# A change to a kernel

A Trainium2 kernel in Tile. Each change is traced through the code before it is run; then its result is given, and at the end why.

## The inputs

From the reference program:

~~~python
D_MODEL = 1024
BATCH = 1
SEQ = 1024
DEPTH = 1
DEC_BATCH = 8
DEC_SEQ = 4
PAST_LEN = 8192
PAGE_SIZE = 128
D_MIX = D_MODEL
D_SSD = D_MIX // 2
SSD_HEAD_DIM = 64
SSD_HEADS = D_SSD // SSD_HEAD_DIM
SSD_GROUPS = 2
SSD_STATE = 128
SSD_CONV_W = 4
SSD_CHUNK = 128
SSD_CONV_DIM = D_SSD + 2 * SSD_GROUPS * SSD_STATE
D_S5 = D_MIX - D_SSD
S5_CH = 16
S5_GROUPS = D_S5 // S5_CH
S5_STATE = 64
S5_DT_MIN = 0.001
S5_DT_MAX = 0.1
SSD_DT_MIN = 0.001
SSD_DT_MAX = 0.1
D_FF = -(-8 * D_MODEL // (3 * 256)) * 256
IN_PROJ = D_SSD + SSD_CONV_DIM + SSD_HEADS + D_S5
N_ADA = 6
EPS = 1e-6
kernel_name = "hymba_ssd_s5_adaln_decode_step"
~~~

The reference program's inputs, by name, type and shape:

~~~text
x_prompt: float32 [1, 1024, 1024]
x_sample: float32 [8, 4, 1024]
c_prompt: float32 [1, 1024]
c_sample: float32 [8, 1024]
state_ssd: float32 [1, 8, 8, 64, 128]
state_conv: float32 [1, 8, 3, 1024]
state_s5_re: float32 [1, 8, 32, 64]
state_s5_im: float32 [1, 8, 32, 64]
w_ada: float32 [1, 1024, 6144]
b_ada: float32 [1, 6144]
norm1_g: float32 [1, 1024]
w_in: float32 [1, 1024, 2056]
conv_w: float32 [1, 4, 1024]
conv_b: float32 [1, 1024]
ssd_dt_bias: float32 [1, 8]
ssd_A_log: float32 [1, 8]
ssd_D: float32 [1, 8]
ssd_norm_g: float32 [1, 512]
s5_A_re: float32 [1, 32, 64]
s5_A_im: float32 [1, 32, 64]
s5_log_step: float32 [1, 32]
s5_B_re: float32 [1, 32, 64, 16]
s5_B_im: float32 [1, 32, 64, 16]
s5_C_re: float32 [1, 32, 16, 64]
s5_C_im: float32 [1, 32, 16, 64]
s5_D: float32 [1, 512]
w_glu: float32 [1, 512, 512]
b_glu: float32 [1, 512]
w_out: float32 [1, 1024, 1024]
norm2_g: float32 [1, 1024]
w_ffn_gate: float32 [1, 1024, 2816]
w_ffn_up: float32 [1, 1024, 2816]
w_ffn_down: float32 [1, 2816, 1024]
w_ada_f: float32 [1024, 2048]
b_ada_f: float32 [2048]
normf_g: float32 [1024]
~~~

## The kernel

This version passes the check below. Parts that the changes do not touch are left out, as marked.

~~~python
import numpy as np
import concourse.bass as bass
from concourse import mybir
F32 = mybir.dt.float32
F32R = mybir.dt.float32r
I32 = mybir.dt.int32
AF = mybir.ActivationFunctionType
ALU = mybir.AluOpType
# ... lines 9 to 16 stand in the diff
               ("mgt", 128), ("dmask", 16), ("same", 8), ("scmask", 64)):
    CST[_n] = (_o, _w)
    _o += _w
    if _n == "msgt":
        CST1 = _o
# ... lines 22 to 34 left out
MAN = {mybir.EngineType.PE}
MAN0 = {mybir.EngineType.PE, mybir.EngineType.DVE, mybir.EngineType.Activation, mybir.EngineType.Pool}
def build(tc, nc, A, O):
    V, S, G, T, SY = nc.vector, nc.scalar, nc.gpsimd, nc.tensor, nc.sync
    mult, add, sub = ALU.mult, ALU.add, ALU.subtract
    uid = [0]
    def nm(p):
        uid[0] += 1
        return f"{p}_{uid[0]}"
    stack = []
    def pool(name, side="left", **k):
        p = tc.tile_pool(name=name, bufs=k.pop("bufs", 1), side=side, **k)
        h = p.__enter__()
        stack.append((name, p))
        return h
    def close(name):
        for i in range(len(stack) - 1, -1, -1):
            if stack[i][0] == name:
                stack.pop(i)[1].__exit__(None, None, None)
                return
    cp = pool("const")
    st = pool("stream")
    ub = pool("ub")
# ... lines 58 to 65 left out
    drp = pool("dram", space=DRAM)
# ... lines 67 to 69 left out
    def dma(o, i):
        if anchor[0] is None:
            return SY.dma_start(o, i)
        with tc.issue_after(anchor[0].ins):
            return SY.dma_start(o, i)
    def tl(p, shape, tag, dt=F32, bufs=1):
        return p.tile(shape, dt, tag=tag, name=nm(tag), bufs=bufs)
    def ps(shape=(128, 512)):
        return phase["pool"].tile(list(shape), F32, tag="ps", name=nm("ps"), bufs=phase["ps"])
    def psm():
        return phase["pool"].tile([128, 512], F32, tag="mm", name=nm("mm"), bufs=phase["mm"])
    def tt(e, o, a, b, op):
        e.tensor_tensor(o, a, b, op)
    def ts(o, a, s1, s2=None, o0=mult, o1=add, e=None):
        if s2 is None:
            (e or V).tensor_scalar(o, a, s1, None, o0)
        else:
            (e or V).tensor_scalar(o, a, s1, s2, o0, o1)
    def stt(o, a, s, b, o0, o1):
        V.scalar_tensor_tensor(o, a, s, b, o0, o1)
    def act(o, a, f, bias=0.0, scale=1.0):
        S.activation(o, a, f, bias=bias, scale=scale)
    def mm(o, l, r, start=True, stop=True):
        T.matmul(o, l, r, start=start, stop=stop)
# ... lines 94 to 97 left out
    C = {n: cst[:, o:o + w] if o < CST1 else cst2[:, o - CST1:o - CST1 + w] for n, (o, w) in CST.items()}
    P = {n: par[:, o:o + w] if o < PAR1 else par2[:, o - PAR1:o - PAR1 + w] for n, (o, w) in PAR.items()}
    ones = tl(cp, [128, 128], "ones")
    V.memset(ones, 1.0)
    ident = C["ident"]
    c1 = tl(cp, [128, 64], "c1")
    cs = tl(cp, [128, 8, 32], "cs")
    mod = tl(cp, [128, 64, 9], "mod")
    def raw_tile():
        return tl(st, [128, 2048], "raw", bufs=2)
    def split_h(raw, h, e, to=None):
        hi, lo = to or [tl(st, [128, 1024], t, F32R, bufs=2) for t in ("wh", "wl")]
        r = raw[:, 1024 * h:1024 * h + 1024]
        act(hi, r, AF.Copy)
        tt(e, lo, r, hi.bitcast(F32), sub)
        return hi, lo
    def split_w(raw, lo_eng):
        return [split_h(raw, h, lo_eng[h] if type(lo_eng) is tuple else lo_eng) for h in range(2)]
    def pair(src, lo_eng=G):
        raw = raw_tile()
        dma(raw, src)
        return split_w(raw, lo_eng)
    def group(o, wk, rk, mid=None):
        n = len(wk)
        for s in range(3):
            for k in range(n):
                if mid and n * s + k in mid:
                    mid[n * s + k]()
                w = wk[k][1 if s == 2 else 0]
                r = rk[k][1 if s == 1 else 0]
                mm(o, w, r, start=(s == 0 and k == 0), stop=(s == 2 and k == n - 1))
    def ada_load(m0, n, p, tag, bufs):
        raw = tl(p, [128, 1024 * n], tag, bufs=bufs).rearrange("p (k c) -> p k c", k=8)
        ld = dma(raw, A["w_ada"][m0 // 2].rearrange("p (k c) -> p k c", c=256)[:, :, 128 * (m0 % 2):128 * (m0 % 2 + n)])
        return raw, ld
    def ada_mm(raw, n, pt="pa"):
        pa = pap.tile([128, 512], F32, tag=pt, name=nm("pa"), bufs=1)
# ... lines 135 to 152 left out
    def ada(m0, n, p, tag, bufs, pt="pa"):
        raw, ld = ada_load(m0, n, p, tag, bufs)
        ada_fin(m0, n, *ada_mm(raw, n, pt))
        return ld
    ada_next = [16]
    def ada_more(n):
        for _ in range(n):
            if ada_next[0] < 64:
                ada(ada_next[0], 1, st, "arw", 1)
                ada_next[0] += 1
    ada_raw = [None]
    ada_open = [None]
    def ada_a():
        m = ada_next[0]
        if ada_raw[0] is not None:
            ada_open[0] = (m, 1) + ada_mm(ada_raw[0], 1)
            m = ada_next[0] = m + 1
        ada_raw[0] = ada_load(m, 1, st, "arw", 1)[0] if m < 64 else None
    def ada_b():
        ada_fin(*ada_open[0])
# ... lines 173 to 182 stand in the diff
        if table:
            act(t, ms, AF.Sqrt)
            V.reciprocal(y, t)
        else:
            V.tensor_scalar(it, ms.bitcast(I32), 1, None, ALU.logical_shift_right)
            yield
            V.tensor_scalar(it, it, -1, 0x5F3759DF, mult, add)
            yield
        for r in (2,) if table else range(3):
# ... lines 192 to 197 left out
    def root_table(src):
        dm = tl(cp, [128, 1], "dm")
        act(dm, src, AF.Square)
        act(dm, dm, AF.Sqrt)
    def nbt(pt="nb"):
        return pap.tile([128, 512], F32, tag=pt, name=nm("nb"), bufs=1)
    def rstd(accs, w, pt, table=False):
        p1, rs, n, steps = rstd_steps(accs, w, pt, table)
        for _ in steps:
            pass
        return p1, rs, n
    def rstd_steps(accs, w, pt, table=False):
        p1 = nbt(pt)
# ... lines 211 to 215 left out
        rs = tl(cp, [128, 4], "rs", bufs=2)[:, 0:n]
        return p1, rs, n, rsqrt_steps(rs, p1[:, 384:384 + 2 * n].rearrange("p (c z) -> p c z", z=2)[:, :, 0], n,
                                      1.0 / 1024, table)
    def spread(p1, rs, n):
        for c in range(n):
            mm(p1[:, 128 * c:128 * c + 128], rs[:, c:c + 1].to_broadcast([128, 128]), ident)
        return p1
    def norm_mod(b, k, d, x, rstd, ia, ib, w):
        wp = w if b < 2 else 256
        stt(d[:, 0:wp], x[:, 0:wp], mod[:, ia + k, 0:1], rstd[:, 0:wp], mult, mult)
        if b == 2:
            a = mod[:, ia + k, 1:9].unsqueeze(2).to_broadcast([128, 8, 4])
            bb = mod[:, ib + k, 1:9].unsqueeze(2).to_broadcast([128, 8, 4])
            dv = d[:, 256:288].rearrange("p (b l) -> p b l", l=4)
# ... lines 230 to 232 left out
    def bias_hl(b, k, d, ib, hi, lo, w, full, e):
        wp = w if b < 2 else 256
# ... lines 235 to 242 left out
    def sq_acc(acc, src, w, first, e, p=None, bufs=2):
# ... lines 244 to 251 left out
    def ub_tiles(b):
        w = BL[b][1]
        return (tl(ub, [128, 8, w], f"uh{b}", F32R), tl(ub, [128, 8, w], f"ul{b}", F32R))
# ... lines 255 to 260 left out
        raw = tl(xp, [128, 2048], "araw", bufs=3).rearrange("p (k c) -> p k c", k=8)
# ... lines 262 to 268 left out
        c0, w = BL[b]
# ... lines 270 to 303 left out
        c0, w = BL[b]
# ... lines 305 to 308 left out
        wp = BL[b][1] if b < 2 else 256
# ... lines 310 to 322 left out
    og = {}
    def u_mm(b, k):
        w = BL[b][1]
        for hh, p in ((0, 0), (0, 2), (1, 0), (1, 2), (0, 1), (1, 1)):
# ... lines 327 to 335 left out
        c0, w = BL[b]
# ... lines 337 to 347 left out
        rs = tl(cp, [128, 9], "rs", bufs=2)[:, 0:3 * n]
# ... lines 349 to 356 left out
        rb = tl(xp, [128, w], f"rb{b}")
        act(rb, PQ[b][:, 0:w], AF.Copy)
        RB.append(rb)
        og[1, b] = ps()
    def warm(n):
        for _ in range(n):
            mm(og[0, 2][:, 0:128], ones, ones)
    def wk8(w):
        return [(w[0][:, 128 * k:128 * k + 128], w[1][:, 128 * k:128 * k + 128]) for k in range(8)]
# ... lines 366 to 371 left out
    U = [ub_tiles(b) for b in range(3)]
    dtraw = tl(cp, [128, 9, 8], "dtraw")
    with tc.manual_schedule(engines=MAN0):
# ... lines 375 to 387 left out
        rs = stat_r(0, 2)
# ... lines 389 to 422 left out
        rs = stat_r(2, 1)
# ... lines 424 to 463 left out
    og = [og[hh, b] for hh in range(2) for b in range(3)]
    ws = pair(A["w_in"][1], V)
# ... lines 466 to 485 left out
    tmp = tl(st, [128, 1024], "arw")
# ... lines 487 to 514 left out
    p1 = nbt("pa")
# ... lines 516 to 529 left out
    ta, tb, tn = s16("ta"), s16("tb"), s16("tn")
# ... lines 531 to 547 left out
    step, mag, th = s16("step"), s16("mag"), s16("th")
# ... lines 549 to 585 left out
    def cmul(e, ore, oim, ar, ai, br, bi, t1, t2, conj=False):
# ... lines 587 to 655 left out
        t0 = 4 * q
# ... lines 657 to 689 left out
        for g2 in range(2):
# ... lines 691 to 696 left out
        ks = tl(s5, [128, 240], "ks")
# ... lines 698 to 719 left out
        t0 = 4 * q
# ... lines 721 to 735 left out
        t1, t2 = tl(s5, sq3, "tp1"), tl(s5, sq3, "tp2")
        g2 = tl(s5, [128, 2, 4, 128], "g2", bufs=2)
# ... lines 738 to 815 left out
        for b, (c0, wd) in enumerate(BL):
# ... lines 817 to 831 left out
    ws = pair(A["w_in"][2], G)
# ... lines 833 to 842 left out
    for i in range(4):
        ws = pair(A["w_in"][4 + i], G)
        for h in range(2):
            xst = conv_tile((4, 5, 6, 7, 0, 1, 2, 3)[2 * i + h], ws[h])
            ada_more(2)
    dma(O["convp"], convp)
    dma(O["convs"], convs)
    close("s5")
# ... lines 851 to 859 stand in the diff
    def z_unit(h, b):
        c0, wd = BL[b]
        o = in_group(ws[h], b)
        act(yT[:, 2 + h, c0:c0 + wd], o[:, 0:wd], AF.Copy)
    ST = {}
    def ct(c, shape, tag, bufs):
        if c == 8:
            return tl(sd, shape, tag + "8")
        return tl(sd, shape, tag, bufs=bufs)
# ... lines 869 to 888 left out
    def ssd_a(c):
# ... lines 890 to 911 left out
        rows = [slice(0, n)] if c < 8 else [slice(32 * j, 32 * j + 32) for j in range(4)]
# ... lines 913 to 1014 left out
    def smp_state(q, js):
# ... lines 1016 to 1018 left out
        for g in range(2):
            for j in js:
                r = slice(32 * j, 32 * j + 32)
                mm(pst[j][:, 256 * g:256 * g + 256], Bm[r, g],
                   s["Xd"][r, 4 * g:4 * g + 4].rearrange("p h q -> p (h q)"))
        for j in js:
# ... lines 1025 to 1051 stand in the diff
    ts(bg2, P["b_glu"], 0.5)
# ... lines 1053 to 1073 stand in the diff
            for i in range(2):
                sq_acc(acc, yT[:, 2 * g + i, c0:c0 + w], w, i == 0, V)
            GN[b].append(acc)
    def gn_stat(b):
        p1 = nbt()
        for g in range(2):
            for c in range(3):
                i = 6 * g + 2 * c
                mm(p1[:, 384 + i:385 + i], GN[b][g][:, 128 * c:128 * c + 128], ones[:, 0:1])
        rs = tl(gl, [128, 6], "grs", bufs=2)
# ... lines 1084 to 1102 stand in the diff
    PG, PV = [G] * 4, [G, V, G, V]
    with tc.manual_schedule(engines=MAN):
        ada_a()
        glu_load(0)
        z_unit(0, 0)
# ... lines 1108 to 1114 left out
        dma(yT[:, 0:2, :], zd.rearrange("m p t -> p m t"))
        smp_load(0)
        ssd_a(1)
        h = ssd_b(0, None)
        ssd_a(8)
        smp_out(0)
# ... lines 1121 to 1126 stand in the diff
        glu_in(0)
        ssd_yd(8)
        h = ssd_b(1, h)
        ssd_a(2)
        ssd_r(3, PV)
        glu_in(1)
        ada_a()
        ada_b()
# ... lines 1135 to 1168 left out
        gn_out(0, 0)
        h = ssd_b(5, h)
        gn_sq(1)
        glus(wg, 2)
        gn_out(0, 1)
        glus(wg, 2)
        ada_a()
        ssd_a(7)
# ... lines 1177 to 1192 stand in the diff
    ada_more(40 - ada_next[0])
    close("sd")
# ... lines 1195 to 1494 stand in the diff
            s5p=(128, 2, 16), s5s=(128, 2, 16, 8))
def pack(I):
    f = np.float32
    I = {k: np.asarray(v) for k, v in I.items()}
    A = {}
    x = np.concatenate([I["x_prompt"][0], I["x_sample"].reshape(32, 1024)], 0)
    A["xT"] = x.T.reshape(8, 128, 1056)
    wa = np.concatenate([I["w_ada"][0], I["w_ada_f"]], 1)
    A["w_ada"] = wa.reshape(8, 128, 32, 256).transpose(2, 1, 0, 3).reshape(32, 128, 2048)
    def tiles(w, kt):
        n = w.shape[1] // 128
        t = w.reshape(kt, 128, n, 128).transpose(2, 1, 0, 3).reshape(n, 128, kt * 128)
        return t
    def pairs(t):
        n = t.shape[0] // 2
        return t.reshape(n, 2, 128, t.shape[2]).transpose(0, 2, 1, 3).reshape(n, 128, -1)
    wi = I["w_in"][0]
    wt = np.concatenate([wi[:, 1544:2056], wi[:, 0:512], wi[:, 1024:1536], wi[:, 512:1024]], 1)
    A["w_in"] = pairs(tiles(wt, 8))
    wd = np.zeros((1024, 32), f)
# ... lines 1515 to 1529 stand in the diff
        a = a.reshape(16, 2, 64, *r)
        return np.moveaxis(a, 0, 2).reshape(128, 16, *r)
    A["s5bc"] = np.stack([gp(I["s5_B_re"][0]), gp(I["s5_B_im"][0]),
                          gp(I["s5_C_re"][0].transpose(0, 2, 1)), gp(I["s5_C_im"][0].transpose(0, 2, 1))], 1)
    A["s5v"] = np.concatenate([gp(I["s5_A_re"][0]), gp(I["s5_A_im"][0]),
                               gp(np.broadcast_to(I["s5_log_step"][0][:, None], (32, 64)))], 1)
    def col(v):
        return v.reshape(-1, 128).T
# ... lines 1538 to 1577 left out
def unpack(R):
    y = R["yT"].reshape(1024, 1056).T
    yp = np.ascontiguousarray(y[:1024]).reshape(1, 1024, 1024)
# ... lines 1581 to 1592 left out
    return tuple(np.ascontiguousarray(a) for a in o)
def kernel(**inputs):
# ... lines 1595 to 1599 left out
    A = {n: nc.dram_tensor(n, a.shape, F32, kind="ExternalInput").ap() for n, a in arrays.items()}
    O = {n: nc.dram_tensor(n, s, F32, kind="ExternalOutput").ap() for n, s in OUTS.items()}
# ... lines 1602 to 1605 left out
~~~

## The check

Each version is built for the chip and then run in the instruction-level simulator with its race detector on. The run must end, and the outputs must be finite and agree with the reference within bounds. A version can fail by a data race, a semaphore race, a deadlock, NaN or inf, wrong values, a read of memory that it has not written, or a refusal by the build. The simulator fills memory that was never written with NaN and refuses most reads of bytes that still belong to an earlier tile. Tile gives a tile its slot at its first write; tiles of one tag take their slots in the order in which the code first writes them, while other ready work may be reordered; a deadlock over slots is found when the kernel is built.

## Change 1, to the kernel above

~~~diff
--- before.py
+++ after.py
@@ -9,8 +9,8 @@
 PSUM = bass.MemoryType.PSUM
 DRAM = bass.MemoryType.DRAM
 BL = ((0, 384), (384, 384), (768, 288))
-NF = 22
-GROUPS = (4, 4, 4, 3, 3, 4)
+NB = 264
+NP = 11
 CST = {}
 _o = 0
 for _n, _w in (("ident", 128), ("mle", 128), ("sel", 9), ("smq", 2), ("msle", 32), ("msgt", 32),
@@ -173,10 +173,10 @@
     def rsqrt(o, ssq, n, scale, table=False):
         for _ in rsqrt_steps(o, ssq, n, scale, table):
             pass
-    def rsqrt_steps(o, ssq, n, scale, table=False):
-        ms = tl(cp, [128, 9], "rq_m", bufs=2)[:, 0:n]
-        t = tl(cp, [128, 9], "rq_t", bufs=2)[:, 0:n]
-        it = tl(cp, [128, 9], "rq_i", I32, bufs=2)[:, 0:n]
+    def rsqrt_steps(o, ssq, n, scale, table=False, rows=128):
+        ms = tl(cp, [128, 9], "rq_m", bufs=2)[0:rows, 0:n]
+        t = tl(cp, [128, 9], "rq_t", bufs=2)[0:rows, 0:n]
+        it = tl(cp, [128, 9], "rq_i", I32, bufs=2)[0:rows, 0:n]
         ts(ms, ssq, scale, 1e-6, mult, add)
         yield
         y = it.bitcast(F32)
@@ -851,9 +851,9 @@
     close("s5c")
     close("cv")
     psum_phase("2", 2, 4)
-    yp = pool("yp")
+    yp = pool("yp", side="right")
     yT = tl(yp, [128, 4, 1056], "yT")
-    gl = pool("gl")
+    gl = pool("gl", side="right")
     sd = pool("sd", side="right")
     xadv = xad.rearrange("m p t -> p m t")
     ws = pair(A["w_in"][3], G)
@@ -1025,27 +1025,29 @@
             hb = HS.pop(4 * q + j)
             tt(V, hb, hb, pst[j], add)
             dma(O["ssds"][4 * q + j], hb)
-    MX = [ub_tiles(b) for b in range(3)]
-    def natural(gq, b):
-        n = 48 if b < 2 else 32
-        return gq[:, :, 8 + 48 * b:8 + 48 * b + n].rearrange("p i n -> p n i")
+    MXT = {}
+    def mix_tiles():
+        close("ub")
+        mxp = pool("mx")
+        for h in range(2):
+            for k in range(8):
+                for n in range(2):
+                    MXT[h, k, n] = tl(mxp, [128, 528], f"m{h}{k}{n}", F32R)
+        return mxp
+    def mx(h, k, b):
+        return MXT[h, k, b // 2][:, NB * (b % 2):NB * (b % 2) + NB]
     def glu_load(q):
         GQ[q] = tl(gl, [128, 8, 136], "gq")
         dma(GQ[q], ygd[128 * q:128 * q + 128])
     GQ = {}
     def glu_in(q):
         gq = GQ.pop(q)
-        for b in range(3):
-            wp = 384 if b < 2 else 256
-            mh, ml_ = MX[b]
-            parts = [(natural(gq, b), slice(0, wp), 8)]
-            if b == 2:
-                parts.append((gq[:, 0:4, 0:8].rearrange("p l n -> p n l"), slice(256, 288), 4))
-            for src, sl, r in parts:
-                hi = mh[:, q, sl].rearrange("p (n r) -> p n r", r=r)
-                lo = ml_[:, q, sl].rearrange("p (n r) -> p n r", r=r)
-                act(hi, src, AF.Copy)
-                tt(G, lo, src, hi.bitcast(F32), sub)
+        for n, c0, c1, part in ((0, 0, 528, gq[:, :, 8:74]), (1, 0, 496, gq[:, :, 74:136]),
+                                (1, 496, 528, gq[:, 0:4, 0:8])):
+            src = part.rearrange("p i n -> p n i")
+            hi, lo = (MXT[h, q, n][:, c0:c1].rearrange("p (n r) -> p n r", r=src.shape[2]) for h in range(2))
+            act(hi, src, AF.Copy)
+            tt(G, lo, src, hi.bitcast(F32), sub)
         if q < 3:
             glu_load(q + 1)
     bg2 = tl(cp, [128, 4], "bg2")
@@ -1053,21 +1055,20 @@
     def glu_unit(wg, m, b):
         wv = [(wg[m // 2][0][:, 512 * (m % 2) + 128 * k:512 * (m % 2) + 128 * k + 128],
                wg[m // 2][1][:, 512 * (m % 2) + 128 * k:512 * (m % 2) + 128 * k + 128]) for k in range(4)]
-        c0, w = BL[b]
-        mh, ml_ = MX[b]
+        w = NB
         o = psm()
-        group(o[:, 0:w], wv, [(mh[:, k, :], ml_[:, k, :]) for k in range(4)])
+        group(o[:, 0:w], wv, [(mx(0, k, b), mx(1, k, b)) for k in range(4)])
         sg = tl(gl, [128, 384], "sg", bufs=2)[:, 0:w]
         act(sg, o[:, 0:w], AF.Tanh, bias=bg2[:, m:m + 1], scale=0.5)
         act(sg, sg, AF.Copy, 0.5, 0.5)
         gf = tl(gl, [128, 384], "gf", bufs=2)[:, 0:w]
-        tt(V, gf, mh[:, m, :].bitcast(F32), ml_[:, m, :].bitcast(F32), add)
+        tt(V, gf, mx(0, m, b).bitcast(F32), mx(1, m, b).bitcast(F32), add)
         tt(V, gf, gf, sg, mult)
-        act(mh[:, 4 + m, :], gf, AF.Copy)
-        tt(G, ml_[:, 4 + m, :], gf, mh[:, 4 + m, :].bitcast(F32), sub)
+        act(mx(0, 4 + m, b), gf, AF.Copy)
+        tt(G, mx(1, 4 + m, b), gf, mx(0, 4 + m, b).bitcast(F32), sub)
     GN = {}
     def gn_sq(b):
-        c0, w = BL[b]
+        c0, w = NB * b, NB
         GN[b] = []
         for g in range(2):
             acc = tl(gl, [128, 384], "gac", bufs=2)
@@ -1084,19 +1085,19 @@
         rsqrt(rs, p1[:, 384:396].rearrange("p (c z) -> p c z", z=2)[:, :, 0], 6, 1.0 / 256)
         GN[b] = rs
     def gn_out(b, g):
-        c0, w = BL[b]
-        mh, ml_ = MX[b]
+        c0, w = NB * b, NB
         rs = GN[b]
         pb = nbt()
         for c in range(3):
-            mm(pb[:, 128 * c:128 * c + 128], rs[:, 3 * g + c:3 * g + c + 1].to_broadcast([128, 128]), ident)
+            n = min(128, w - 128 * c)
+            mm(pb[:, 128 * c:128 * c + n], rs[:, 3 * g + c:3 * g + c + 1].to_broadcast([128, 128]), ident[:, 0:n])
         for i in range(2):
             m = 2 * g + i
             gf = tl(gl, [128, 384], "gf", bufs=2)[:, 0:w]
             stt(gf, yT[:, m, c0:c0 + w], P["norm_g"][:, m:m + 1], pb[:, 0:w], mult, mult)
-            act(mh[:, m, :], gf, AF.Copy)
-            tt(G, ml_[:, m, :], gf, mh[:, m, :].bitcast(F32), sub)
-    GU = [(m, b) for b in range(3) for m in range(4)]
+            act(mx(0, m, b), gf, AF.Copy)
+            tt(G, mx(1, m, b), gf, mx(0, m, b).bitcast(F32), sub)
+    GU = [(m, b) for b in range(4) for m in range(4)]
     def glus(wg, n):
         for _ in range(n):
             glu_unit(wg, *GU.pop(0))
@@ -1121,6 +1122,7 @@
         z_unit(1, 1)
         ssd_r(2, PV)
         z_unit(1, 2)
+        mxp = mix_tiles()
         wg = pair(A["w_glu"])
         act(yT[:, 2:4, :], yT[:, 2:4, :], AF.Silu)
         y_gate(0, HS.pop("Ec"))
@@ -1177,16 +1179,22 @@
         gn_stat(1)
         ada_b()
         h = ssd_b(6, h)
+        gn_sq(2)
         ada_a()
         glus(wg, 4)
         ada_b()
         h = ssd_b(7, h)
+        gn_sq(3)
+        gn_stat(2)
         gn_out(1, 1)
         gn_out(1, 0)
-    gn_sq(2)
-    gn_stat(2)
-    gn_out(2, 0)
-    gn_out(2, 1)
+        glus(wg, 2)
+        gn_stat(3)
+        gn_out(2, 0)
+        gn_out(2, 1)
+        glus(wg, 2)
+        gn_out(3, 0)
+        gn_out(3, 1)
     dma(O["ssdp"], h)
     ada_next[0] += 1
     ada_fin(ada_next[0] - 1, 1, *ada_mm(ada_raw[0], 1))
@@ -1195,300 +1203,393 @@
     close("gl")
     close("yp")
     psum_phase("3", 6, 0)
-    x2p = pool("x2", side="right")
-    x2 = tl(x2p, [128, 8, 1056], "x2")
-    acc2 = [tl(x2p, [128, 384], "acc2", bufs=4) for b in range(3)]
-    def residual(o, m, b, ig, c0=None, w=None):
-        if c0 is None:
-            c0, w = BL[b]
-        wp = w if b < 2 else 256
-        d = x2[:, m, c0:c0 + wp]
-        stt(d, o[:, 0:wp], mod[:, ig + m, 0:1], d, mult, add)
-        if b == 2:
-            tmp = tl(x2p, [128, 8, 4], "rtmp", bufs=2)
-            tt(V, tmp, o[:, 256:288].rearrange("p (b l) -> p b l", l=4),
-               mod[:, ig + m, 1:9].unsqueeze(2).to_broadcast([128, 8, 4]), mult)
-            ds_ = x2[:, m, 1024:1056].rearrange("p (b l) -> p b l", l=4)
+    vb0 = pool("vb0")
+    x2p1 = pool("x2p1")
+    x2p0 = pool("x2p0")
+    hpA = pool("hpA", side="right")
+    x2 = [tl(p, [128, 8, 528], "x2") for p in (x2p0, x2p1)]
+    acc2 = [tl(x2p1, [128, NB], f"acc{b}") for b in range(4)]
+    x2d = drp.tile([128, 8, 1056], F32, tag="x2d", name="x2d")
+    hd = {(p, n): drp.tile([128, NB * NP], F32, tag=f"hd{p}{n}", name=f"hd{p}{n}") for p in range(1, 8) for n in range(2)}
+    wd = [drp.tile([4, 128, 128 * NP], F32, tag=f"wd{q}", name=f"wd{q}") for q in range(4)]
+    def residual(o, m, b):
+        n, c0 = b // 2, NB * (b % 2)
+        wp = NB if b < 3 else 232
+        d = x2[n][:, m, c0:c0 + wp]
+        stt(d, o[:, 0:wp], mod[:, 16 + m, 0:1], d, mult, add)
+        if b == 3:
+            tmp = tl(x2p1, [128, 8, 4], "rtmp", bufs=2)
+            tt(V, tmp, o[:, 232:264].rearrange("p (b l) -> p b l", l=4),
+               mod[:, 16 + m, 1:9].unsqueeze(2).to_broadcast([128, 8, 4]), mult)
+            ds_ = x2[1][:, m, 496:528].rearrange("p (b l) -> p b l", l=4)
             tt(V, ds_, ds_, tmp, add)
-    def out_group(w, m, b):
-        c0, wd = BL[b]
+    def square(acc, src, first):
+        if first:
+            act(acc, src, AF.Square)
+        else:
+            sq = tl(cp, [128, 384], "sq", bufs=2)[:, 0:NB]
+            act(sq, src, AF.Square)
+            tt(V, acc, acc, sq, add)
+    def out_group(w, m, b, mid=None):
         o = psm()
-        group(o[:, 0:wd], wk8(w), [(MX[b][0][:, k, :], MX[b][1][:, k, :]) for k in range(8)])
-        residual(o, m, b, 16)
-        sq_acc(acc2[b], x2[:, m, c0:c0 + wd], wd, m == 0, V)
-    hp = pool("hp")
-    VV = []
-    def norm2_a(b, k):
-        c0, w = BL[b]
-        if k % 2 == 0:
-            N2[b, k // 2] = tl(hp, [128, 1056], ("hh", "hl")[k // 2 % 2], F32, bufs=5)
-        t = N2[b, k // 2][:, 384 * (k % 2):384 * (k % 2) + w]
-        norm_mod(b, k, t, x2[:, k, c0:c0 + w], Q[b], 32, 24, w)
-    def norm2(b, k):
-        c0, w = BL[b]
-        if k == 0:
-            VV.append(ub_tiles(b))
-        for j in range(k + 2 if k else 0, min(k + 2, 7) + 1):
-            norm2_a(b, j)
-        t = N2[b, k // 2][:, 384 * (k % 2):384 * (k % 2) + w]
-        bias_hl(b, k, t, 24, VV[b][0][:, k, :], VV[b][1][:, k, :], w, b == 2 or k % 4 != 3, G)
-    def gate_mm(w, b, mid=None):
-        o = psm()
-        group(o[:, 0:BL[b][1]], wk8(w), [(VV[b][0][:, k, :], VV[b][1][:, k, :]) for k in range(8)], mid)
-        return o
-    def gated(og, ou, hh_, hl_, b):
-        c0, w = BL[b]
-        sg = tl(hp, [128, 384], "sgt", bufs=2)[:, 0:w]
-        act(sg, og[:, 0:w], AF.Silu)
-        tt(V, sg, sg, ou[:, 0:w], mult)
-        act(hh_[:, c0:c0 + w], sg, AF.Copy)
-        tt(V, hl_[:, c0:c0 + w], sg, hh_[:, c0:c0 + w].bitcast(F32), sub)
-    N2 = {}
-    Q = [None] * 3
+        group(o[:, 0:NB], wk8(w), [(mx(0, k, b), mx(1, k, b)) for k in range(8)], mid)
+        residual(o, m, b)
+        n = b // 2
+        square(acc2[b], x2[n][:, m, NB * (b % 2):NB * (b % 2) + NB], m == 0)
+        if b % 2:
+            dma(x2d[:, m, 528 * n:528 * n + 528], x2[n][:, m, :])
+    def stat(accs, p1, i, table):
+        for e, acc in enumerate(accs):
+            for c in range(3):
+                q = i + 6 * e + 2 * c
+                mm(p1[0:88, q:q + 1], acc[:, 88 * c:88 * c + 88], ones[:, 0:1])
+        n = 3 * len(accs)
+        rs = tl(cp, [128, 9], "rs", bufs=2)[0:88, 0:n]
+        return rs, rsqrt_steps(rs, p1[0:88, i:i + 2 * n].rearrange("p (c z) -> p c z", z=2)[:, :, 0], n, 1.0 / 1024, table, 88)
+    def flat(rs, e, pb):
+        for c in range(3):
+            mm(pb[:, 88 * c:88 * c + 88], rs[:, 3 * e + c:3 * e + c + 1].to_broadcast([88, 128]), ident[0:88, 0:88])
+    PL = [[(mxp, f"m{h}{k}{n}") for k in range(8) for h in range(2)] for n in range(2)]
+    PL[0] = [(vb0, f"v{i}") for i in range(12)] + PL[0]
+    PLACE = {}
+    VF = [{}, {}]
+    def place(at, dt=F32R):
+        return at[0].tile([128, 2, NB], dt, tag=at[1], name=nm(at[1]), bufs=1)
+    def norm2(n, rb):
+        x = x2[n]
+        wp = 528 if n == 0 else 496
+        for kh in range(2):
+            for e in range(2):
+                d = x[:, 4 * kh:4 * kh + 4, NB * e:NB * e + NB]
+                tt(V, d, d, rb[e][:, 0:NB].unsqueeze(1).to_broadcast([128, 4, NB]), mult)
+            for k in range(4 * kh, 4 * kh + 4):
+                d = x[:, k, 0:wp]
+                if k % 2:
+                    act(d, d, AF.Identity, bias=mod[:, 24 + k, 0:1], scale=mod[:, 32 + k, 0:1])
+                else:
+                    ts(d, d, mod[:, 32 + k, 0:1], mod[:, 24 + k, 0:1])
+            if n:
+                dv = x[:, 4 * kh:4 * kh + 4, 496:528].rearrange("p k (b l) -> p k b l", l=4)
+                for q, op in ((32, mult), (24, add)):
+                    tt(V, dv, dv, mod[:, q + 4 * kh:q + 4 * kh + 4, 1:9].unsqueeze(3).to_broadcast([128, 4, 8, 4]), op)
+        b11, b12, b21, b22 = (x[:, 4 * kh:4 * kh + 4, NB * e:NB * e + NB] for kh in range(2) for e in range(2))
+        def form(p, src, e):
+            PLACE[n, p] = PL[n][0:4]
+            del PL[n][0:4]
+            VF[n][p] = []
+            for h in range(2):
+                s = src[:, 2 * h:2 * h + 2]
+                hi, lo = (place(PLACE[n, p][2 * h + i]) for i in range(2))
+                act(hi, s, AF.Copy)
+                tt(e, lo, s, hi.bitcast(F32), sub)
+                VF[n][p] += [(hi[:, i], lo[:, i]) for i in range(2)]
+        form(1, b11, V)
+        tt(V, b11, b12, b11, sub)
+        tt(V, b12, b22, b12, sub)
+        form(3, b22, G)
+        tt(V, b22, b22, b11, sub)
+        form(6, b22, V)
+        form(5, b11, G)
+        form(2, b21, V)
+        form(7, b12, G)
+        tt(V, b21, b21, b22, sub)
+        form(4, b21, V)
+    ORD = (1, 6, 5, 2, 7, 4, 3)
+    OPEN = (1, 6, 5, 4)
+    BANK = {1: 1, 2: 1, 6: 6, 7: 6, 5: 5, 3: 5, 4: 4}
+    WS = [(st, "wh", 2), (st, "wl", 2), (st, "wh", 2), (st, "wl", 2), (hpA, "wf", 1)]
+    wsi = [0]
+    def wslot():
+        p, t, n = WS[wsi[0] % len(WS)]
+        wsi[0] += 1
+        return tl(p, [128, 1024], t, F32R, bufs=n)
+    def product(o, wv, xv, first, mid=None):
+        n = len(wv)
+        for s in range(3):
+            for k in range(n):
+                if mid and n * s + k in mid:
+                    mid[n * s + k]()
+                T.matmul(o, wv[k][1 if s == 2 else 0], xv[k][1 if s == 1 else 0], start=first and s == 0 and k == 0,
+                         stop=(s == 2 and k == n - 1), skip_group_check=True)
+    def gu_forms(j, mat):
+        raw = raw_tile()
+        dma(raw, A["w_gu"][j, mat])
+        a11, a12, a21, a22 = (raw[:, 512 * q:512 * q + 512] for q in range(4))
+        sm = tl(st, [128, 1024], "arw")
+        a, c = sm[:, 0:512], sm[:, 512:1024]
+        F = {}
+        def form(p, src):
+            t = wslot()
+            hi, lo = t[:, 0:512], t[:, 512:1024]
+            act(hi, src, AF.Copy)
+            tt(G, lo, src, hi.bitcast(F32), sub)
+            F[p] = [(hi[:, 128 * k:128 * k + 128], lo[:, 128 * k:128 * k + 128]) for k in range(4)]
+        form(1, a11)
+        tt(V, a, a21, a22, add)
+        tt(V, c, a, a11, sub)
+        form(6, c)
+        form(5, a)
+        form(2, a12)
+        tt(V, a, a11, a21, sub)
+        form(7, a)
+        form(4, a22)
+        tt(V, c, a12, c, sub)
+        form(3, c)
+        return F
+    HB = [{}, {}]
+    def gt(p, t, n):
+        return tl(p, [128, NB], f"{t}{n}")
+    def hid(j, p, n, t):
+        dma(hd[p, n][:, NB * j:NB * j + NB], t)
+    def post(j, mat, p, n):
+        s = HB[n]
+        o = s[BANK[p]][:, 0:NB]
+        q = "gu"[mat]
+        if p == 1:
+            s["X"] = gt(hpA, q + "x", n)
+            act(s["X"], o, AF.Copy)
+        elif p == 6:
+            s["U"] = gt(hpA, q + "u", n)
+            tt(V, s["U"], s["X"], o, add)
+        elif p == 2:
+            if mat == 0:
+                s["h11"] = gt(hpA, "g1", n)
+                act(s["h11"], o, AF.Silu)
+            else:
+                tt(V, s["h11"], s["h11"], o, mult)
+                hid(j, 1, n, s["h11"])
+        elif p == 7:
+            tt(V, s["X"], s["X"], o, add)
+            e = gt(hpA, "g2" if mat == 0 else "ue", n)
+            tt(V, e, s["X"], s[5][:, 0:NB], add)
+            if mat == 0:
+                s["h22"] = e
+                act(e, e, AF.Silu)
+            else:
+                tt(V, s["h22"], s["h22"], e, mult)
+                hid(j, 3, n, s["h22"])
+        elif p == 4:
+            x = s["X"]
+            tt(V, x, x, o, add)
+            if mat == 0:
+                s["h21"] = x
+                act(x, x, AF.Silu)
+            else:
+                tt(V, s["h21"], s["h21"], x, mult)
+                hid(j, 2, n, s["h21"])
+        elif p == 3:
+            u = s["U"]
+            tt(V, u, u, o, add)
+            if mat == 0:
+                s["h12"] = u
+                act(u, u, AF.Silu)
+                return
+            h11, h12, h21, h22 = (s[t] for t in ("h11", "h12", "h21", "h22"))
+            tt(V, h12, h12, u, mult)
+            t1, t2, t4 = (gt(hpB, t, n) for t in ("ta", "tb", "tc"))
+            tt(G, t1, h12, h11, sub)
+            hid(j, 5, n, t1)
+            tt(G, h12, h22, h12, sub)
+            hid(j, 7, n, h12)
+            tt(G, t2, h22, t1, sub)
+            hid(j, 6, n, t2)
+            tt(G, t4, h21, t2, sub)
+            hid(j, 4, n, t4)
+    def gu(j, mat, ns, F, mids={}):
+        for p in ORD:
+            for n in ns:
+                if p in OPEN:
+                    HB[n][p] = psm()
+                product(HB[n][BANK[p]][:, 0:NB], F[p], VF[n][p], p in OPEN, mids.get((p, n)))
+                post(j, mat, p, n)
+    def dn_sums(j):
+        raw = raw_tile()
+        dma(raw.rearrange("p (q c) -> p q c", q=16), A["w_dn"].rearrange("q p c -> p q c")[:, :, 128 * j:128 * j + 128])
+        a11, a12, a21, a22 = (raw[:, 512 * q:512 * q + 512] for q in range(4))
+        sm = tl(st, [128, 1024], "arw")
+        a, c = sm[:, 0:512], sm[:, 512:1024]
+        tt(V, a, a21, a22, add)
+        tt(V, c, a, a11, sub)
+        tt(V, a21, a11, a21, sub)
+        tt(V, a12, a12, c, sub)
+        for q, t in enumerate((a, c, a21, a12)):
+            dma(wd[q].rearrange("m p c -> p m c")[:, :, 128 * j:128 * j + 128], t.rearrange("p (m c) -> p m c", m=4))
     anchor[0] = xst
-    for i in range(4):
-        ws = pair(A["w_out"][i])
-        for hh in range(2):
-            dma(x2[:, 2 * i + hh, :], A["xT"][2 * i + hh])
-        if i < 3:
-            for b in range(3):
-                for hh in range(2):
-                    out_group(ws[hh], 2 * i + hh, b)
-    raw = raw_tile()
-    dma(raw, A["w_gu"][0])
-    with tc.manual_schedule(engines=MAN0):
-        hh_ = tl(hp, [128, 1056], "hh", F32R, bufs=5)
-        hl_ = tl(hp, [128, 1056], "hl", F32R, bufs=5)
-        def stat(b):
-            Q[b] = rstd_steps([acc2[b]], BL[b][1], ("nb", "pa")[b % 2], True)
-        def step(b, n):
-            for _ in range(n):
-                next(Q[b][3], None) if type(Q[b]) is tuple else 0
-        def flat(b):
-            Q[b] = spread(*Q[b][:3])
-        def last(hh, b, mid=None):
-            o = psm()
-            group(o[:, 0:BL[b][1]], wk8(ws[hh]), [(MX[b][0][:, k, :], MX[b][1][:, k, :]) for k in range(8)], mid)
-            return o
-        def sqr(hh, b):
-            c0, wd = BL[b]
-            SQ[b] = tl(cp, [128, 384], "sq", bufs=2)
-            act(SQ[b][:, 0:wd], x2[:, 6 + hh, c0:c0 + wd], AF.Square)
-        def addsq(b):
-            wd = BL[b][1]
-            tt(V, acc2[b][:, 0:wd], acc2[b][:, 0:wd], SQ[b][:, 0:wd], add)
-        def res(o, hh, b):
-            residual(o, 6 + hh, b, 16)
-        SQ = {}
-        root_table(x2[:, 0, 0:1])
-        o = last(0, 0)
-        res(o, 0, 0)
-        sqr(0, 0)
-        addsq(0)
-        o = last(1, 0)
-        res(o, 1, 0)
-        sqr(1, 0)
-        addsq(0)
-        oa = last(0, 1, {13: lambda: (stat(0), step(0, 99)), 20: lambda: flat(0)})
-        ob = last(1, 1, {})
-        wgt = split_h(raw, 0, G, [tl(hp, [128, 1056], t, F32R, bufs=5)[:, 0:1024] for t in ("hh", "hl")])
-        norm2(0, 0)
-        res(oa, 0, 1)
-        sqr(0, 1)
-        norm2(0, 1)
-        addsq(1)
-        norm2(0, 2)
-        norm2(0, 3)
-        res(ob, 1, 1)
-        sqr(1, 1)
-        norm2(0, 4)
-        addsq(1)
-        oc = last(0, 2, {20: lambda: stat(1)})
-        norm2(0, 5)
-        step(1, 2)
-        wup = split_h(raw, 1, G)
-        0
-        norm2(0, 6)
-        step(1, 99)
-        od = last(1, 2, {8: lambda: flat(1)})
-        0
-        res(oc, 0, 2)
-        sqr(0, 2)
-        norm2(0, 7)
-        0
-        addsq(2)
-        og = gate_mm(wgt, 0)
-        norm2(1, 0)
-        norm2(1, 1)
-        res(od, 1, 2)
-        sqr(1, 2)
-        norm2(1, 2)
-        addsq(2)
-        ou = gate_mm(wup, 0, {8: lambda: stat(2)})
-        norm2(1, 3)
-        norm2(1, 4)
-        norm2(1, 5)
-        step(2, 2)
-        norm2(1, 6)
-        step(2, 99)
-        norm2(1, 7)
-        gated(og, ou, hh_, hl_, 0)
-        og = gate_mm(wgt, 1, {8: lambda: flat(2)})
-        ou = gate_mm(wup, 1)
-        for k in range(0, 8):
-            norm2(2, k)
-        gated(og, ou, hh_, hl_, 1)
-        og = gate_mm(wgt, 2)
-        ou = gate_mm(wup, 2)
-        gated(og, ou, hh_, hl_, 2)
-    yTv = O["yT"].rearrange("k p t -> p k t")
-    def final_mul(k, pb, rb, c0, w, on_g):
-        d = x2[:, k, c0:c0 + w]
-        if on_g:
-            tt(G, d, d, rb, mult)
-        else:
-            tt(V, d, d, pb[:, 0:w], mult)
-    def final_add(b, k, c0, w, on_v, nd):
-        wp = w if b < 2 else 256
-        d = x2[:, k, c0:c0 + w]
-        if on_v:
-            ts(d[:, 0:wp], d[:, 0:wp], mod[:, 56 + k, 0:1], mod[:, 48 + k, 0:1])
-        else:
-            act(d[:, 0:wp], d[:, 0:wp], AF.Identity, bias=mod[:, 48 + k, 0:1], scale=mod[:, 56 + k, 0:1])
-        if b == 2:
-            dv = d[:, 256:288].rearrange("p (b l) -> p b l", l=4)
-            for q, op in ((56, mult), (48, add)):
-                tt(V, dv, dv, mod[:, q + k, 1:9].unsqueeze(2).to_broadcast([128, 8, 4]), op)
-        if k % nd == nd - 1:
-            ks = slice(k + 1 - nd, k + 1)
-            dma(yTv[:, ks, c0:c0 + w], x2[:, ks, c0:c0 + w])
-    f0 = 0
-    for gi, gn in enumerate(GROUPS):
-        last = gi == len(GROUPS) - 1
-        hts = []
-        for f in range(f0, f0 + gn):
-            if f:
-                wgt, wup = pair(A["w_gu"][f])
-                hh_ = tl(hp, [128, 1056], "hh", F32R, bufs=5)
-                hl_ = tl(hp, [128, 1056], "hl", F32R, bufs=5)
-                for b in range(3):
-                    og = gate_mm(wgt, b)
-                    ou = gate_mm(wup, b)
-                    gated(og, ou, hh_, hl_, b)
-            hts.append((hh_, hl_))
-            ada_more(2 if f < 4 else 1)
-        f0 += gn
-        if last:
-            root_table(hts[-1][0][:, 1055:1056].bitcast(F32))
-            ws = []
-            spare = [t.rearrange("p k t -> p (k t)") for t in ub_tiles(0)]
-            for i in range(2):
-                raw = raw_tile()
-                dma(raw, A[f"w_dn{gi}"][:, 2048 * i:2048 * i + 2048])
-                for hh in range(2):
-                    q = 2 * i + hh
-                    if q < 2:
-                        hi, lo = (tl(st, [128, 1024], t, F32R, bufs=2) for t in ("wh", "wl"))
-                    else:
-                        hi, lo = (t[:, 1024 * (q - 2):1024 * (q - 2) + 1024] for t in spare)
-                    r = raw[:, 1024 * hh:1024 * hh + 1024]
-                    act(hi, r, AF.Copy)
-                    tt(G, lo, r, hi.bitcast(F32), sub)
-                    ws.append((hi, lo))
-            pieces = ((0, 0, 512), (2, 768, 288), (1, 512, 256))
-            on_g = ((0, 2, 4, 6, 7,), (0, 2, 4, 6, 7,), (1, 4, 6,))
-            on_v = ((), (2, 6,), (3, 5, 7,))
-            pend, nrm = None, {}
-            sqt = tl(ub, [128, 8, 384], "uh1").rearrange("p k t -> p (k t)").rearrange("p (m t) -> p m t", t=512)
-            acct = tl(ub, [128, 8, 384], "ul1").rearrange("p k t -> p (k t)").rearrange("p (m t) -> p m t", t=512)
-            rbt = tl(ub, [128, 8, 288], "uh2").rearrange("p k t -> p (k t)")
-            def norm_a():
-                i, accs, w = pend
-                nrm[i] = rstd(accs, w, ("nb", "pa")[i % 2], True)
-            def norm_b():
-                i, accs, w = pend
-                pb = spread(*nrm[i])
-                rb = rbt[:, 512 * i:512 * i + w]
-                act(rb, pb[:, 0:w], AF.Copy)
-                nrm[i] = pb, rb
-            def norm_m(k):
-                i, accs, w = pend
-                final_mul(k, *nrm[i], pieces[i][1], w, k in on_g[i])
-            def norm_o(k):
-                i, accs, w = pend
-                final_add(*pieces[i][:1], k, *pieces[i][1:], k in on_v[i], (1, 1, 2)[i])
-            with tc.manual_schedule(engines=MAN0):
-                for i, (b, c0, w) in enumerate(pieces):
-                    accs = [acct[:, 2 * i + e] for e in range(2)]
-                    adds = []
-                    hk = ((0, 2), (2, 4), (3, 5))[i]
-                    for m in range(8):
-                        wv = []
-                        for k in range(gn):
-                            q, o_ = divmod(128 * (gn * m + k), 1024)
-                            wv.append((ws[q][0][:, o_:o_ + 128], ws[q][1][:, o_:o_ + 128]))
-                        o = psm()
-                        group(o[:, 0:w], wv, [(x[0][:, c0:c0 + w], x[1][:, c0:c0 + w]) for x in hts])
-                        if pend and m == hk[0]:
-                            norm_a()
-                        if pend and m == hk[1]:
-                            norm_b()
-                        residual(o, m, b, 40, c0, w)
-                        xm = x2[:, m, c0:c0 + w]
-                        if m < 2:
-                            if w % 128:
-                                V.memset(accs[m][:, w:384], 0.0)
-                            act(accs[m][:, 0:w], xm, AF.Square)
-                        elif i == 2 and m >= 6:
-                            accs.append(sqt[:, m - 2])
-                            act(accs[-1][:, 0:w], xm, AF.Square)
-                        else:
-                            act(sqt[:, m - 2, 0:w], xm, AF.Square)
-                            adds.append((V if m % 2 else G, accs[m % 2][:, 0:w], sqt[:, m - 2, 0:w]))
-                        while len(adds) > (2 if m < 7 else 0):
-                            e, a, q = adds.pop(0)
-                            tt(e, a, a, q, add)
-                        if pend:
-                            for k in range(8):
-                                if ((9, 9, 9, 9, 9, 9, 9, 9), (4, 4, 4, 5, 5, 6, 6, 7), (5, 5, 6, 6, 7, 7, 9, 9))[i][k] == m:
-                                    norm_m(k)
-                            for k in range(8):
-                                if ((9, 9, 9, 9, 9, 9, 9, 9), (5, 5, 6, 6, 6, 7, 7, 7), (6, 6, 7, 7, 9, 9, 9, 9))[i][k] == m:
-                                    norm_o(k)
-                    if i == 2:
-                        for k in range(8):
-                            if ((9, 9, 9, 9, 9, 9, 9, 9), (4, 4, 4, 5, 5, 6, 6, 7), (5, 5, 6, 6, 7, 7, 9, 9))[i][k] > 7:
-                                norm_m(k)
-                        for k in (4, 5, 6, 7)[:0]:
-                            norm_o(k)
-                        old, pend = pend, (i, accs, w)
-                        norm_a()
-                        pend = old
-                        for k in (4, 5, 6, 7)[0:]:
-                            norm_o(k)
-                    pend = (i, accs, w)
-                norm_b()
-                for k in range(8):
-                    norm_m(k)
-                for k in (0, 1, 2, 3, 4, 5, 6, 7):
-                    norm_o(k)
-            break
+    Q = {}
+    with tc.manual_schedule(engines=MAN):
         for i in range(4):
+            ws = pair(A["w_out"][i])
+            for hh in range(2):
+                for n in range(2):
+                    dma(x2[n][:, 2 * i + hh, :], A["xT"][2 * i + hh][:, 528 * n:528 * n + 528])
+            if i < 3:
+                for b in range(4):
+                    for hh in range(2):
+                        out_group(ws[hh], 2 * i + hh, b)
+        root_table(x2[0][:, 0, 0:1])
+        def q_stat(n, table):
+            rb = [nbt("nb"), nbt("pa")]
+            rs, steps = stat(acc2[2 * n:2 * n + 2], rb[0], 384, table)
+            for _ in steps:
+                pass
+            Q[n] = rs, rb
+        def q_flat(n):
+            rs, rb = Q[n]
+            for e in range(2):
+                flat(rs, e, rb[e])
+            norm2(n, rb)
+        for b in range(2):
+            for hh in range(2):
+                out_group(ws[hh], 6 + hh, b)
+        out_group(ws[0], 6, 2, {22: lambda: q_stat(0, True)})
+        out_group(ws[1], 7, 2)
+        out_group(ws[0], 6, 3, {4: lambda: q_flat(0)})
+        out_group(ws[1], 7, 3)
+        close("x2p0")
+        vb1 = pool("vb1", side="right")
+        PL[1] += [(vb1, f"w{i}") for i in range(12)]
+        F = gu_forms(0, 0)
+        gu(0, 0, (0,), F, {(5, 0): {0: lambda: q_stat(1, False)}, (7, 0): {0: lambda: q_flat(1)}})
+        close("x2p1")
+        hpB = pool("hpB")
+        gu(0, 1, (0,), gu_forms(0, 1))
+        WS += [(hpB, "wg", 2)] * 2
+        for mat in range(2):
+            gu(0, mat, (1,), gu_forms(0, mat))
+        for j in range(1, NP):
+            for mat in range(2):
+                gu(j, mat, (0, 1), gu_forms(j, mat))
+            dn_sums(j - 1)
+            if j == NP - 1:
+                dn_sums(j)
+        DS = [at for p in (1, 6, 5, 4, 3) for n in range(2) for at in PLACE[n, p]]
+        dsi = [0]
+        RT = {}
+        for ab, q in (((1, 2), 2), ((1, 1), 2), ((2, 1), 7), ((2, 2), 7)):
+            for n in range(2):
+                at = PLACE[(0 if ab in ((1, 2), (2, 1)) else 1), q]
+                RT[ab + (n,)] = [place(at[2 * n + i], F32) for i in range(2)]
+        def tok(p, n):
+            out = []
+            for jj in range(6):
+                w = min(2, NP - 2 * jj)
+                hi, lo = (place(DS[(dsi[0] + i) % len(DS)]) for i in range(2))
+                dsi[0] += 2
+                t = tl(hpB, [128, 2, NB], "ts", bufs=4)[:, 0:w]
+                dma(t, hd[p, n][:, 528 * jj:528 * jj + NB * w].rearrange("p (w c) -> p w c", w=w))
+                act(hi[:, 0:w], t, AF.Copy)
+                tt(V, lo[:, 0:w], t, hi[:, 0:w].bitcast(F32), sub)
+                out += [(hi[:, i], lo[:, i]) for i in range(w)]
+            return out
+        def dn_form(p, mp, spare=False):
             raw = raw_tile()
-            dma(raw[:, 0:256 * gn], A[f"w_dn{gi}"][i])
-            hi = tl(st, [128, 1024], "wh", F32R, bufs=2)
-            lo = tl(st, [128, 1024], "wl", F32R, bufs=2)
-            act(hi[:, 0:256 * gn], raw[:, 0:256 * gn], AF.Copy)
-            tt(G, lo[:, 0:256 * gn], raw[:, 0:256 * gn], hi[:, 0:256 * gn].bitcast(F32), sub)
-            for hh in range(2):
-                m = 2 * i + hh
-                off = 128 * gn * hh
-                wv = [(hi[:, off + 128 * k:off + 128 * k + 128], lo[:, off + 128 * k:off + 128 * k + 128])
-                      for k in range(gn)]
-                for b, (c0, w) in enumerate(BL):
-                    o = psm()
-                    group(o[:, 0:w], wv, [(x[0][:, c0:c0 + w], x[1][:, c0:c0 + w]) for x in hts])
-                    residual(o, m, b, 40)
+            dma(raw[:, 0:128 * NP], {1: A["w_dn"][mp], 2: A["w_dn"][4 + mp], 4: A["w_dn"][12 + mp],
+                                     5: wd[0][mp], 6: wd[1][mp], 7: wd[2][mp], 3: wd[3][mp]}[p])
+            if spare:
+                parts = []
+                for c0 in range(0, 128 * NP, 512):
+                    hl = [place(DS[(dsi[0] + i) % len(DS)]).rearrange("p a c -> p (a c)") for i in range(2)]
+                    dsi[0] += 2
+                    w = min(512, 128 * NP - c0)
+                    parts.append((c0, w, hl[0][:, 0:w], hl[1][:, 0:w]))
+            else:
+                t0, t1, t2 = wslot(), wslot(), wslot()
+                parts = (0, 1024, t0, t1), (1024, 384, t2[:, 0:384], t2[:, 512:896])
+            out = []
+            for c0, w, hi, lo in parts:
+                act(hi, raw[:, c0:c0 + w], AF.Copy)
+                tt(G, lo, raw[:, c0:c0 + w], hi.bitcast(F32), sub)
+                out += [(hi[:, c:c + 128], lo[:, c:c + 128]) for c in range(0, w, 128)]
+            return out
+        accF = {}
+        xsi = [0]
+        def total(a, e, n, mp):
+            m, b = 2 * mp + a - 1, 2 * n + e - 1
+            r = RT[a, e, n][mp // 2][:, mp % 2]
+            xs = tl(hpA, [128, NB], ("ux0", "ux1", "uu0", "uu1")[xsi[0] % 4])
+            xsi[0] += 1
+            dma(xs, x2d[:, m, NB * b:NB * b + NB])
+            wp = NB if b < 3 else 232
+            stt(r[:, 0:wp], r[:, 0:wp], mod[:, 40 + m, 0:1], xs[:, 0:wp], mult, add)
+            if b == 3:
+                rv = r[:, 232:264].rearrange("p (b l) -> p b l", l=4)
+                tt(V, rv, rv, mod[:, 40 + m, 1:9].unsqueeze(2).to_broadcast([128, 8, 4]), mult)
+                tt(V, r[:, 232:264], r[:, 232:264], xs[:, 232:264], add)
+            first = b not in accF
+            if first:
+                accF[b] = tl(hpA, [128, NB], ("gx0", "gx1", "gu0", "gu1")[b])
+            square(accF[b], r, first)
+        def dpost(p, mp, n, o):
+            r = {ae: RT[ae + (n,)][mp // 2][:, mp % 2] for ae in ((1, 1), (1, 2), (2, 1), (2, 2))}
+            if p == 1:
+                act(r[1, 2], o, AF.Copy)
+            elif p == 2:
+                tt(V, r[1, 1], r[1, 2], o, add)
+                total(1, 1, n, mp)
+            elif p == 6:
+                tt(V, r[1, 2], r[1, 2], o, add)
+            elif p == 7:
+                tt(V, r[2, 1], r[1, 2], o, add)
+            elif p == 5:
+                tt(V, r[2, 2], r[2, 1], o, add)
+                tt(V, r[1, 2], r[1, 2], o, add)
+                total(2, 2, n, mp)
+            elif p == 3:
+                tt(V, r[1, 2], r[1, 2], o, add)
+                total(1, 2, n, mp)
+            else:
+                tt(V, r[2, 1], r[2, 1], o, add)
+                total(2, 1, n, mp)
+        yTv = O["yT"].rearrange("k p t -> p k t")
+        QF = {}
+        def f_stat(b):
+            p1 = nbt(("nb", "pa")[b // 2])
+            rs, steps = stat([accF[b]], p1, 384, True)
+            for _ in steps:
+                pass
+            QF[b] = rs, p1
+        def f_out(b):
+            rs, p1 = QF[b]
+            flat(rs, 0, p1)
+            n, e = b // 2, b % 2 + 1
+            wp = NB if b < 3 else 232
+            for a in (1, 2):
+                for h in range(2):
+                    t = RT[a, e, n][h]
+                    m0 = 4 * h + a - 1
+                    tt(V, t, t, p1[:, 0:NB].unsqueeze(1).to_broadcast([128, 2, NB]), mult)
+                    for i in range(2):
+                        m = m0 + 2 * i
+                        d = t[:, i, 0:wp]
+                        act(d, d, AF.Identity, bias=mod[:, 48 + m, 0:1], scale=mod[:, 56 + m, 0:1])
+                    if b == 3:
+                        dv = t[:, :, 232:264].rearrange("p k (b l) -> p k b l", l=4)
+                        for q, op in ((56, mult), (48, add)):
+                            tt(V, dv, dv, mod[:, q + m0:q + m0 + 3:2, 1:9].unsqueeze(3).to_broadcast([128, 2, 8, 4]), op)
+                    dma(yTv[:, m0:m0 + 3:2, NB * b:NB * b + NB], t)
+        ada_raw[0] = None
+        ada_a()
+        for p in (1, 2, 6, 7, 5, 3, 4):
+            xt = [tok(p, n) for n in range(2)]
+            last = p == 4
+            if p == 1:
+                root_table(RT[1, 2, 0][0][:, 0, 0:1])
+            wf = {}
+            for i in range(8):
+                mp, n = (i % 4, i // 4) if last else (i // 2, i % 2)
+                if mp not in wf:
+                    wf[mp] = dn_form(p, mp, last and mp > 1)
+                o = psm()[:, 0:NB]
+                mid = {}
+                if ada_next[0] < 64:
+                    mid = {4: ada_a, 20: ada_b}
+                elif last:
+                    mid = {2: {4: lambda: f_stat(1), 28: lambda: f_out(1)}, 3: {4: lambda: f_stat(3), 28: lambda: f_out(3)},
+                           4: {16: lambda: f_stat(0)}, 5: {4: lambda: f_out(0)}}.get(i)
+                product(o, wf[mp], xt[n], True, mid)
+                dpost(p, mp, n, o)
+        f_stat(2)
+        f_out(2)
     for n, p in reversed(stack):
         p.__exit__(None, None, None)
 OUTS = dict(yT=(8, 128, 1056), ssdp=(128, 512), ssds=(8, 128, 512), convp=(128, 8, 3), convs=(128, 8, 8, 3),
@@ -1515,15 +1616,10 @@
     wd[:, 0:8] = wi[:, 1536:1544]
     A["wdt"] = wd.reshape(8, 128, 32).transpose(1, 0, 2)
     A["w_out"] = pairs(tiles(I["w_out"][0], 8))
-    g, u = tiles(I["w_ffn_gate"][0], 8), tiles(I["w_ffn_up"][0], 8)
-    A["w_gu"] = np.concatenate([g, u], 2)
+    A["w_gu"] = np.stack([w.reshape(2, 4, 128, NP, 2, 128).transpose(3, 2, 4, 0, 1, 5).reshape(NP, 128, 2048)
+                          for w in (I["w_ffn_gate"][0], I["w_ffn_up"][0])], 1)
     A["w_glu"] = tiles(I["w_glu"][0], 4).transpose(1, 0, 2).reshape(128, 2048)
-    dn = I["w_ffn_down"][0]
-    f0 = 0
-    for gi, gn in enumerate(GROUPS):
-        t = tiles(dn[128 * f0:128 * (f0 + gn)], gn)
-        A[f"w_dn{gi}"] = pairs(t) if gi < len(GROUPS) - 1 else t.transpose(1, 0, 2).reshape(128, -1)
-        f0 += gn
+    A["w_dn"] = I["w_ffn_down"][0].reshape(NP, 2, 128, 4, 2, 128).transpose(4, 1, 3, 2, 0, 5).reshape(16, 128, 128 * NP)
     A["h0T"] = I["state_ssd"][0].transpose(0, 3, 1, 2).reshape(8, 128, 512)
     def gp(a):
         r = a.shape[2:]
~~~

### Trace

1. Hunks in order.
- Constants: `NB = 264`, `NP = 11` replace `NF`, `GROUPS`.
- `rsqrt_steps` gains `rows`.
- `yp`, `gl` move to the right side.
- `MX` becomes `MXT`: 32 tiles [128,528] F32R in a new pool `mx`, opened after `close("ub")`; `glu_in` is resliced.
- `glu_unit`, `gn_sq`, `gn_out` use four blocks of 264; `GU` has 16 units.
- `mix_tiles()` is called inside the manual schedule; the `gn_*` calls for b=2 move inside it, and those for b=3 are added.
- Phase 3: new pools `vb0,x2p1,x2p0,hpA,vb1,hpB`; DRAM tiles `x2d,hd,wd`; seven-product FFN; tags of `mx`, `wh`, `wl`, `arw`, `raw` reused; PSUM tags `mm`, `nb`, `pa`.
- `pack`: new layouts of `w_gu`, `w_dn`.

2. `glu_in`. `gq[:, :, 8:74]` is 66×8 = 528 columns; `74:136` is 62×8 = 496; `gq[:, 0:4, 0:8]` is 32. The total is 1056, in the old token order. Closed.

3. Group norm at w=264. `gn_stat` reads `GN[b][g][:, 128*c:128*c+128]` up to column 384, while the data ends at 264. Who writes 264:384? The body of `sq_acc` is left out. `gn_out` c=2 has n=8, but its stationary operand spans all 128 partitions of `rs` against `ident[:, 0:8]`, so a NaN in rows 8..127 would spread. This stays open; the old w=288 block had the same need.

4. Is `yT` complete before `gn_sq(2)` and `gn_sq(3)`? Block 2 is columns 528:792, chunks 4..6, issued after `ssd_b(6, h)`. Block 3 is 792:1056, after `ssd_b(7, h)` and chunk 8. `gn_sq(1)` needs 264:528, which reaches chunk 4, and follows `ssd_b(5, h)`. `gn_sq(0)` is in left-out lines. `gac` has bufs=2: `gn_sq(2)` takes both slots. `gn_sq(3)` waits for the readers in `gn_stat(2)`, traced next, whose PE matmuls need nothing from `gn_sq(3)`. A fixed vector order could cycle only if the `nb` slot depended on later DVE work; MAN fixes only PE. GLU units must precede `gn_out` of their block, which overwrites k=0..3. With 8 earlier units, 4+2+2 complete 16, and block 3 finishes before `gn_out(3, 0)`.

5. Gate/up algebra. Forms of x: p1=b11, p5=b12−b11, p7=b22−b12, p3=b22, p6=b22−b12+b11, p2=b21, p4=b21−p6. Weights: p6=a21+a22−a11, p5=a21+a22, p7=a11−a21, p3=a12−p6.
- Bank 1 holds P1, then P1+P2 = h11.
- U=P1+P6. Bank 6 then adds P7, so X=P1+P6+P7.
- h22=X+P5, read at p=7, before P3 accumulates at p=3.
- h12=U+P5+P3; h21=X+P4.
- The coefficient of b12 in h12 is −c+a = a11, correct. The coefficient of b11 in h21 is a11+c = a21+a22, and P4 adds a22(b21−b22+b12−b11), leaving a21, correct.
Continued accumulation uses `start=False` on bits set by the opening group. The Trainium skill, PSUM — Partial Sum Buffer, allows a synchronised read mid-group.

6. `mm` banks. Order per mat: 1n0,1n1,6n0,6n1,5n0,5n1 fill six, if `psum_phase("3", 6, 0)` gives six (its body is left out). P2 frees bank 1, so 4n0 and 4n1 find slots. No cycle.

7. `wslot`. Seven forms per mat over five slots, later seven. Each form is freed after its products, issued in ORD 1,6,5,2,7,4,3, the order in which the forms are written. `arw`: `tt(V, a, a11, a21, sub)` follows the readers of `form(5, a)`, a tracked WAR.

8. Placement. PL[0] has 12+16 = 28 = 7×4 places. Form order is 1,3,6,5,2,7,4: forms 1,3,6 go to `vb0`, and form 5 onward reuse `m{h}{k}0`. `q_flat(0)` runs inside `out_group(ws[0], 6, 3)`, after all n=0 readers of `mx`. `square` and the `x2d` DMA of `x2[0]` are traced before the in-place norm. PL[1] is placed after every out_group. Sizes match at 2112 B.

9. `close("x2p0")` then `pool("vb1", side="right")`; `close("x2p1")` then `hpB`. The left stack is mx, vb0, x2p1, x2p0, closed from the top. `close("ub")` happens with `yp`, `gl`, `sd` on the right; other pools are in left-out lines. Phase 3 adds mx 67.6 K, vb0 25.3 K, x2 33.8 K, acc 4.2 K, hpA about 4 K + 14×1056 B, st 36 K, and vb1 25.3 K after x2p0 closes. That is about 194 K plus `const`, which cannot be formed.

10. Down phase, `DS` ring: 5×2×4 = 40 places. `tok` takes 12 per n, 24 per p. p=1 uses 0..23, p=2 uses 24..39 and 0..7, freed after p=1. At p=4, tok takes 24 and the spares take 6+6 = 12, total 36 ≤ 40. `RT` overwrites forms 2 and 7 after the last gu. `hd` index j covers 11×264 = 2904; jj=5 has w=1 and ends at 2640+264. Down algebra: r12=P1, r11=P1+P2, r12+=P6, r21=r12+P7, r22=r21+P5, r12+=P5, +=P3, r21+=P4, as in step 5.

11. Ada pipeline in the down phase. The removed loop called `ada_more` up to 64; now `ada_next` enters at 43. `ada_raw[0] = None; ada_a()` only loads m=43. `mid = {4: ada_a, 20: ada_b}` finishes one m per product: p=1, i=0..7 gives 43..50, p=2 gives 51..58, p=6 gives 59..63. `total` first reads `mod[:, 40 + m]` at p=2, after all eight are written. 48..63 are read at p=4. `pa` is free after `norm2(1)`. Closed.

12. `root_table(RT[1, 2, 0][0][:, 0, 0:1])` at p=1. Who writes `RT[1,2,0][0]` first? The tile comes from `place(..., F32)`, a new tile on a tag of `PLACE[0, 2]`. Its first write is `act(r[1, 2], o, AF.Copy)` in `dpost(1, 0, 0, o)`, traced after the `root_table` call, inside the i loop. `act(dm, src, AF.Square)` therefore reads a tile with no writer, whose bytes belong to the form-2 tile or to no slot. The two earlier uses read written data (`x2[0]`, and `hts` before). No line closes this.

13. Remaining places. Last pass: b=3 completes at p=3 (e=2), b=1 likewise; b=0 after i=3, so `f_stat(0)` at i=4 is valid; b=2 after i=7. The `wf[0]`, `wf[1]` forms hold six of seven slots. The down matmuls have 33 steps, so mid 28 fires. `accF` takes `gx`/`gu` tags after gu ends. `stat` uses 88 rows throughout.

14. Weighing. The read in step 12 happens on every schedule. The builder may refuse a read with no writer, since a slot comes at first write; the Trainium skill does not say. The open items are space (step 9) and the `sq_acc` tail (step 3). The forecast is a read of unwritten or foreign bytes, with a build refusal second.

Verdict before the run: it reads memory that it has not written, or goes out of bounds (chance of passing: 14 in 100).

### Result

The version read memory that it had not written, or went out of bounds.

~~~text
RuntimeError: Attempt to read data for sbuf tensor m020_1586_11987 (id: 1138) accessed memory that's potentially conflicting with
  - m020_489_3822 (line 76, 
~~~

## Trying a fix

Step 12 found this. The read tensor m020_1586_11987 is likely `RT[1, 2, 0][0]`, on the first tag of `PLACE[0, 2]`; m020_489_3822, made at line 76 in `tl`, is the older `mx` tile. The message is cut there. `root_table` needs a written source.

~~~diff
--- before.py
+++ after.py
@@ -1574,5 +1574,5 @@
             last = p == 4
             if p == 1:
-                root_table(RT[1, 2, 0][0][:, 0, 0:1])
+                root_table(xt[0][-1][0][:, 0:1].bitcast(F32))
             wf = {}
             for i in range(8):
~~~

`xt[0][-1]` is the last pair that `tok(1, 0)` returns, and its first member is filled by `act(hi[:, 0:w], t, AF.Copy)` before `root_table` is called. `RT[1, 2, 0][0]` then has `dpost` as its first access. The source still depends on the last `gu`, and no tile or space is added. The down phase after this point has not yet run, so a hidden fault or a wrong value there is the main risk. Chance of passing: 77 in 100.

The patched version passed the check.

The run bears out the cause: with that one source replaced, the check passes; the patched version was not run on a chip. The patch cures the fault, since the new source is written before the call. It keeps the whole change and adds one dependency: `root_table` now waits for the last reload and copy of `tok(1, 0)`. The other printed call of `root_table` reads `x2[0]`, which a DMA has filled, and needs no mending.

## Why change 1 failed

The rule comes from the check: the simulator refuses most reads of bytes that still belong to an earlier tile, and a new tile on a reused tag has no data until its own first write. Before the change, `root_table` took the written `x2` and `hts`. By the printed code only `root_table` reads `dm`, so the stale value reaches no output on a chip (not run); only the checker objects.

The trace in hindsight. Step 12 decided it. Its guess that the bytes belong "to the form-2 tile" is not borne out: the printed part of the message names the `mix_tiles` tile. The doubts in step 3 (`sq_acc` tail), step 6 (`psum_phase` body) and step 9 (space) rested on left-out lines; the patched version keeps all of those lines, so none is a fault under the check. The build did not refuse this read, whose tile is first written later in the code, which settles the doubt in step 14 for this case.

To carry over. For any read of a tile, that of a dummy activation that preloads a table included, check that a write of the bytes read, in that very tile, is traced before the read. A tile newly allocated on a reused tag counts as unwritten even if its slot holds finite bytes.
